# Second-layer attention heads: weight rounding and output rounding moved to ScalarE, query/output square sums by PE transpose plus VectorE reduce, reordered head tails

A Trainium2 kernel in raw Bass, reviewed for correctness before it was run.

## The reference

~~~python
import math
import jax, jax.numpy as jnp
from jax import lax
import numpy as np
D_MODEL = 1024
BATCH = 1
SEQ = 512
DEPTH = 2
N_A_LAYERS = DEPTH // 2
N_B_LAYERS = DEPTH - N_A_LAYERS
SB_HEADS = 16
SB_HEAD_DIM = D_MODEL // SB_HEADS
DIFF_HEAD_DIM = 64
DIFF_HEADS = D_MODEL // (2 * DIFF_HEAD_DIM)
DIFF_V_DIM = 2 * DIFF_HEAD_DIM
ROPE_THETA = 10000.0
Q_BLOCK = 128
EPS = 1e-6
kernel_name = "yoco_stickbreak_diffattn_hybrid"
def rms_norm(x, g):
    xf = x.astype(jnp.float32)
    y = xf * lax.rsqrt(jnp.mean(xf * xf, axis=-1, keepdims=True) + EPS) * g.astype(jnp.float32)
    return y.astype(x.dtype)
def rope_tables(positions, dim):
    inv_freq = ROPE_THETA ** (-jnp.arange(0, dim, 2, dtype=jnp.float32) / dim)
    ang = positions.astype(jnp.float32)[..., None] * inv_freq
    return jnp.cos(ang), jnp.sin(ang)
def apply_rope(t, cos, sin):
    tf = t.astype(jnp.float32)
    t1, t2 = jnp.split(tf, 2, axis=-1)
    out = jnp.concatenate([t1 * cos - t2 * sin, t2 * cos + t1 * sin], axis=-1)
    return out.astype(t.dtype)
def stick_breaking_attention(q, k, v):
    B, H, S, D = q.shape
    nb = S // Q_BLOCK
    scale = 1.0 / math.sqrt(D)
    qb = q.reshape(B, H, nb, Q_BLOCK, D).transpose(2, 0, 1, 3, 4)
    starts = jnp.arange(nb, dtype=jnp.int32) * Q_BLOCK
    key_pos = jnp.arange(S, dtype=jnp.int32)
    kf = k.astype(jnp.float32)
    vf = v.astype(jnp.float32)
    def block(args):
        qblk, t0 = args
        z = jnp.einsum('bhqd,bhkd->bhqk', qblk.astype(jnp.float32), kf) * scale
        tq = t0 + jnp.arange(Q_BLOCK, dtype=jnp.int32)
        strict = key_pos[None, :] < tq[:, None]
        log_1m = jnp.where(strict, jax.nn.log_sigmoid(-z), 0.0)
        suffix = lax.cumsum(log_1m, axis=3, reverse=True) - log_1m
        a = jnp.where(strict, jnp.exp(jax.nn.log_sigmoid(z) + suffix), 0.0)
        return jnp.einsum('bhqk,bhkd->bhqd', a, vf)
    out = lax.map(block, (qb, starts))
    return out.transpose(1, 2, 0, 3, 4).reshape(B, H, S, D)
def differential_attention(q, k, v, lam):
    B, H, _, S, Dh = q.shape
    nb = S // Q_BLOCK
    scale = 1.0 / math.sqrt(Dh)
    qb = q.reshape(B, H, 2, nb, Q_BLOCK, Dh).transpose(3, 0, 1, 2, 4, 5)
    starts = jnp.arange(nb, dtype=jnp.int32) * Q_BLOCK
    key_pos = jnp.arange(S, dtype=jnp.int32)
    kf = k.astype(jnp.float32)
    vf = v.astype(jnp.float32)
    def block(args):
        qblk, t0 = args
        s = jnp.einsum('bhcqd,bhckd->bhcqk', qblk.astype(jnp.float32), kf) * scale
        tq = t0 + jnp.arange(Q_BLOCK, dtype=jnp.int32)
        causal = key_pos[None, :] <= tq[:, None]
        p = jax.nn.softmax(jnp.where(causal, s, -jnp.inf), axis=-1)
        a = p[:, :, 0] - lam * p[:, :, 1]
        return jnp.einsum('bhqk,bhke->bhqe', a, vf)
    out = lax.map(block, (qb, starts))
    return out.transpose(1, 2, 0, 3, 4).reshape(B, H, S, 2 * Dh)
def stick_breaking_layer(x, norm_g, w_in, w_out):
    B, S, _ = x.shape
    h = rms_norm(x, norm_g)
    q, k, v, gate = jnp.split(h @ w_in, 4, axis=-1)
    def heads(t):
        return t.reshape(B, S, SB_HEADS, SB_HEAD_DIM).transpose(0, 2, 1, 3)
    o = stick_breaking_attention(heads(q), heads(k), heads(v))
    o = o.transpose(0, 2, 1, 3).reshape(B, S, D_MODEL).astype(x.dtype)
    return (jax.nn.silu(gate) * o) @ w_out
def shared_kv(x, kv_norm_g, w_kv, k_norm_g, cos, sin):
    B, S, _ = x.shape
    h = rms_norm(x, kv_norm_g)
    k, v = jnp.split(h @ w_kv, 2, axis=-1)
    k = k.reshape(B, S, DIFF_HEADS, 2, DIFF_HEAD_DIM)
    k = apply_rope(rms_norm(k, k_norm_g), cos[:, :, None, None, :], sin[:, :, None, None, :])
    k = k.transpose(0, 2, 3, 1, 4)
    v = v.reshape(B, S, DIFF_HEADS, DIFF_V_DIM).transpose(0, 2, 1, 3)
    return k, v
def diff_layer(x, k, v, norm_g, w_in, q_norm_g, lam_params, subln_g, w_out, layer_idx, cos, sin):
    B, S, _ = x.shape
    h = rms_norm(x, norm_g)
    q, gate = jnp.split(h @ w_in, 2, axis=-1)
    q = q.reshape(B, S, DIFF_HEADS, 2, DIFF_HEAD_DIM)
    q = apply_rope(rms_norm(q, q_norm_g), cos[:, :, None, None, :], sin[:, :, None, None, :])
    q = q.transpose(0, 2, 3, 1, 4)
    lam_init = 0.8 - 0.6 * math.exp(-0.3 * layer_idx)
    lf = lam_params.astype(jnp.float32)
    lam = jnp.exp(jnp.sum(lf[0] * lf[1])) - jnp.exp(jnp.sum(lf[2] * lf[3])) + lam_init
    o = differential_attention(q, k, v, lam)
    o = rms_norm(o, subln_g) * (1.0 - lam_init)
    o = o.transpose(0, 2, 1, 3).reshape(B, S, D_MODEL).astype(x.dtype)
    return (jax.nn.silu(gate) * o) @ w_out
def setup_inputs(seed: int = 0) -> dict:
    key = jax.random.key(seed)
    ks = jax.random.split(key, 16)
    d = D_MODEL
    s_in = d ** -0.5
    x = jax.random.normal(ks[0], (BATCH, SEQ, d), jnp.float32)
    positions = jnp.broadcast_to(jnp.arange(SEQ, dtype=jnp.int32)[None, :], (BATCH, SEQ))
    a_norm_g = 1.0 + 0.02 * jax.random.normal(ks[1], (N_A_LAYERS, d), jnp.float32)
    a_w_in = jax.random.normal(ks[2], (N_A_LAYERS, d, 4 * d), jnp.float32) * s_in
    a_w_out = jax.random.normal(ks[3], (N_A_LAYERS, d, d), jnp.float32) * s_in
    kv_norm_g = 1.0 + 0.02 * jax.random.normal(ks[4], (d,), jnp.float32)
    w_kv = jax.random.normal(ks[5], (d, 2 * d), jnp.float32) * s_in
    k_norm_g = 1.0 + 0.02 * jax.random.normal(ks[6], (DIFF_HEAD_DIM,), jnp.float32)
    b_norm_g = 1.0 + 0.02 * jax.random.normal(ks[7], (N_B_LAYERS, d), jnp.float32)
    b_w_in = jax.random.normal(ks[8], (N_B_LAYERS, d, 2 * d), jnp.float32) * s_in
    b_q_norm_g = 1.0 + 0.02 * jax.random.normal(ks[9], (N_B_LAYERS, DIFF_HEAD_DIM), jnp.float32)
    b_lambda = 0.1 * jax.random.normal(ks[10], (N_B_LAYERS, 4, DIFF_HEAD_DIM), jnp.float32)
    b_subln_g = 1.0 + 0.02 * jax.random.normal(ks[11], (N_B_LAYERS, DIFF_V_DIM), jnp.float32)
    b_w_out = jax.random.normal(ks[12], (N_B_LAYERS, d, d), jnp.float32) * s_in
    return {"x": x, "positions": positions, "a_norm_g": a_norm_g, "a_w_in": a_w_in,
            "a_w_out": a_w_out, "kv_norm_g": kv_norm_g, "w_kv": w_kv, "k_norm_g": k_norm_g,
            "b_norm_g": b_norm_g, "b_w_in": b_w_in, "b_q_norm_g": b_q_norm_g,
            "b_lambda": b_lambda, "b_subln_g": b_subln_g, "b_w_out": b_w_out}
def reference(x, positions, a_norm_g, a_w_in, a_w_out, kv_norm_g, w_kv, k_norm_g,
              b_norm_g, b_w_in, b_q_norm_g, b_lambda, b_subln_g, b_w_out):
    cos, sin = rope_tables(positions, DIFF_HEAD_DIM)
    k_shared = None
    v_shared = None
    for layer in range(DEPTH):
        if layer < N_A_LAYERS:
            x = x + stick_breaking_layer(x, a_norm_g[layer], a_w_in[layer], a_w_out[layer])
        else:
            if layer == N_A_LAYERS:
                k_shared, v_shared = shared_kv(x, kv_norm_g, w_kv, k_norm_g, cos, sin)
            j = layer - N_A_LAYERS
            x = x + diff_layer(x, k_shared, v_shared, b_norm_g[j], b_w_in[j], b_q_norm_g[j],
                               b_lambda[j], b_subln_g[j], b_w_out[j], layer, cos, sin)
    return x
_drawn_inputs = setup_inputs
def setup_inputs(seed=0):
    import zlib
    import numpy as np
    out = dict(_drawn_inputs(seed))
    spreads = {}
    factors = {'a_norm_g': 3.975,
     'kv_norm_g': 5.715,
     'k_norm_g': 7.019,
     'b_norm_g': 5.723,
     'b_q_norm_g': 7.319,
     'b_subln_g': 23.052}
    for name, (base, spread) in spreads.items():
        noise = np.random.default_rng([zlib.crc32(name.encode()), seed]).standard_normal(out[name].shape)
        drawn = base * np.exp(spread * noise) if base else spread * noise
        out[name] = __import__('jax').numpy.asarray(drawn.astype(out[name].dtype))
    for name, factor in factors.items():
        out[name] = (out[name] * factor).astype(out[name].dtype)
    return out
~~~

## The kernel before

This version passed the check below.

Parts that the change does not touch are left out, as marked.

~~~python
import math
from contextlib import ExitStack
import numpy as np
import concourse.bass as bass
from concourse import mybir
P = 128
SEQ = 512
D = 1024
TT = SEQ // P
KT = D // P
DH = 64
EPS = 1e-6
THETA = 10000.0
LAM_INIT = 0.8 - 0.6 * math.exp(-0.3 * 1)
MASKED = -1e30
NO_SIGN = 0x7FFFFFFF
SCALE = 1.0 / math.sqrt(DH)
HALF = 512
F32 = mybir.dt.float32
F32R = mybir.dt.float32r
I32 = mybir.dt.int32
ACT = mybir.ActivationFunctionType
ALU = mybir.AluOpType
AX = mybir.AxisListType
STRIP = {0: (0, 512), 1: (512, 384), 3: (896, 128), 2: (1024, 256)}
QSTRIP = {i: STRIP[TT - 1 - i] for i in range(TT)}
BANKS = [(0, 512), (512, 512), (1024, 256)]
BANK_STRIPS = [[0], [1, 3], [2]]
CAUSAL = 1280
BANK_B = {(c, b): 2 * b + c for c in (0, 1) for b in range(3)}
RING_A, RING_B = 6, 4
G_V = 0
G_QK0 = 14
G_BODY = 20
G_GLAST = G_BODY + 6 * 7
G_OUT = G_GLAST + 2
N_A = G_OUT + 16
H_KV = N_A
H_Q0 = H_KV + 28
H_Q1 = H_KV + 34
H_BODY = H_KV + 36
H_GATES = H_BODY + 4 * 6
H_OUT = H_GATES + 4
N_ALL = H_OUT + 16
assert N_A == 80 and N_ALL == 160
def slot_of(g):
    return (g + 2) % RING_A if g < N_A else (g - N_A) % RING_B
def v_slab(n):
    return G_V + n + (4 if G_V + n >= G_QK0 else 0)
def kv_slab(n):
    return H_KV + n + (2 if H_KV + n >= H_Q0 else 0)
BUSY_A, BUSY_B = 30, 14
SPLITS_B = [(0, 0), (1, 0), (0, 1), (2, 0), (1, 1), (3, 0), (2, 1), (3, 1),
            *((k, to) for k in range(4, KT) for to in (0, 1))]
ACT_HI = [*(v_slab(n) for n in range(RING_A, 16)), *range(G_OUT + RING_A, G_OUT + 16),
          *(kv_slab(n) for n in range(RING_B, 32)), *range(H_OUT + RING_B, H_OUT + 16)]
R_A, R_B, R_K, R_Q0 = 1, 2, 3, 5
R_HEAD = R_Q0 + 1
OUT_BANK_A = [7, 6, 1, 2, 3, 4, 5, 0]
EARLY = RING_A
V_BY_ACT = 6
OUT_BANK_B = [6, 1, 3, 5, 2, 4, 0, 7]
OUT_ORDER_B = [0, 1, 2, 3, 4, 5, 6, 8, 7, 9, 10, 11, 12, 13, 14, 15]
def ring(g):
    return RING_A if g < N_A else RING_B
def loads_of(g):
    s = slot_of(g)
    n = sum(1 for x in range(min(g + 1, N_A)) if slot_of(x) == s)
    return n + sum(1 for x in range(N_A, g + 1) if slot_of(x) == s)
class Steps:
    def __init__(self, eng, sem):
        self.eng, self.sem, self.n, self.off = eng, sem, 0, 0
    def done(self, ins):
        ins.then_inc(self.sem, 1)
        self.n += 1
        return self.n
    def wait(self, n=None):
        self.eng.wait_ge(self.sem, self.off + (self.n if n is None else n))
    def link(self, ins):
        self.done(ins)
        self.wait()
    def enter(self, i, first, per):
        self.off, self.n0, self.per = (i - first) * per, self.n, per
    def leave(self, rounds):
        assert self.n - self.n0 == self.per, (self.n - self.n0, self.per)
        self.n, self.off = self.n0 + rounds * self.per, 0
def build(nc, x, positions, a_norm_g, a_w_in, a_w_out, kv_norm_g, w_kv, k_norm_g, b_norm_g,
# ... lines 88 to 92 left out
    def sb(name, shape, dt=F32, where=ctx):
        return where.enter_context(nc.sbuf_tensor(name, shape, dt))
    def sem(name):
        return ctx.enter_context(nc.semaphore(name))
    def cols(c0, n):
        return slice(c0, c0 + n)
    xs = sb("xs", [P, TT, D])
# ... lines 100 to 165 left out
    bank = ctx.enter_context(nc.psum_tensor("bank", [P, 8, 512], F32))
# ... lines 167 to 274 left out
    def _(sp_):
        def slab(g, src, i=0, per=0):
# ... lines 277 to 280 left out
            if len(src.shape) == 3:
                dst = dst.rearrange("p (a b) -> p a b", a=src.shape[1])
            sp_.dma_start(dst, src).then_inc(s_wl[s], 16)
        def block_slabs(g, w, c0, i=0, per=0):
            for kh in (0, 1):
                slab(g + kh, w[:, 4 * kh:4 * kh + 4, bass.ds(c0, P)], i, per)
        def bulk_slabs(g, w, c0, which=range(2 * KT)):
            for n in which:
                slab(g + n, w[:, n % KT, cols(c0 + n // KT * HALF, HALF)])
# ... lines 290 to 337 left out
    def _(pool):
# ... lines 339 to 351 left out
        nc.gpsimd.affine_select(out=g32[:, 2 * P:3 * P], in_=big, compare_op=ALU.is_gt, fill=0.0, base=0,
                                pattern=[[1, P]], channel_multiplier=-1)
        nc.gpsimd.memset(ones_c, 1.0)
        st.link(nc.gpsimd.memset(sel, 0.0))
        st.link(nc.gpsimd.memset(sel[0:DH, 0:1], 1.0))
        nc.gpsimd.memset(sel[DH:P, 1:2], 1.0).then_inc(s_cst, 1)
        pool.wait_ge(s_cst, 1)
        def waited():
            pool.sem_inc(s_pw, 1)
        def split(g, i=0, per=0):
            s, prior = slot_of(g), g - ring(g)
            if g in ACT_HI:
                pool.wait_ge(s_whia, ACT_HI.index(g) + 1)
                nc.gpsimd.tensor_tensor(w_lo[s][:, :], w_raw[s][:, :], w_hi[s][:, :].bitcast(F32),
                                        ALU.subtract).then_inc(s_w, 1)
                return
            if per:
                pool.wait_ge(s_wl[s], i * 16 + 16 * loads_of(g))
            else:
                pool.wait_ge(s_wl[s], 16 * loads_of(g))
            if prior >= 0:
                pool.wait_ge(s_wu, i * per + (prior + 1))
            waited()
            nc.gpsimd.tensor_copy(w_hi[s][:, :], w_raw[s][:, :]).then_inc(s_whi, 1)
            pool.wait_ge(s_whi, i * per + (g + 1 - sum(a < g for a in ACT_HI)))
            nc.gpsimd.tensor_tensor(w_lo[s][:, :], w_raw[s][:, :], w_hi[s][:, :].bitcast(F32),
                                    ALU.subtract).then_inc(s_w, 1)
        def values_a(p):
            pool.wait_ge(s_pv, p)
            split_pair([v32[:, :, bass.ds(p * P + DH * h, DH)] for h in (0, 1)])
        def split_pair(src):
            waited()
            for h in (0, 1):
                ins = nc.gpsimd.tensor_copy(va_parts[0][h], src[h])
            st.link(ins)
            waited()
            for h in (0, 1):
                ins = nc.gpsimd.tensor_tensor(va_parts[1][h], src[h], va_parts[0][h].bitcast(F32), ALU.subtract)
            ins.then_inc(s_v, 1)
        def split_v(src, dhi, dlo):
            waited()
# ... lines 393 to 395 left out
        for g in range(G_BODY + 2):
            split(g)
        pool.wait_ge(s_vk, V_BY_ACT)
        pool.wait_ge(s_vkd, 2)
        split_pair([v32[:, :, cols(DH * h, DH)] for h in (0, 1)])
        for g in range(G_BODY + 2, G_BODY + 12):
            split(g)
        with pool.Fori(1, KT - 2) as i:
            st.enter(i, 1, 1)
            values_a(i)
            pool.wait_ge(s_sl, i * 6 + 3)
            for j in range(6):
                split(G_BODY + 6 + j, i, 6)
            st.leave(KT - 3)
        values_a(KT - 2)
        pool.wait_ge(s_sl, (KT - 2) * 6 + 3)
        split(G_GLAST)
        split(G_GLAST + 1)
# ... lines 414 to 420 left out
        def key(h):
            pool.wait_ge(s_z, h * 6 + 48)
            split_v(k32[:, bass.ds(h, 1), :].rearrange("p a n -> p (a n)"), k_hi[:, :], k_lo[:, :])
        def value(h):
            pool.wait_ge(s_pv, h + KT)
            split_v(v32[:, :, bass.ds(h * P, P)], vb_hi[:, :, :], vb_lo[:, :, :])
        pool.wait_ge(s_kc, KT)
        split_v(k32[:, 0, :], k_hi[:, :], k_lo[:, :])
        for g in range(H_BODY, H_BODY + 4):
            split(g)
        key(1)
        pool.wait_ge(s_cm, 1)
        split(H_BODY + 4)
        split(H_BODY + 5)
        pool.wait_ge(s_vk, V_BY_ACT + 16)
        split_v(v32[:, :, 0:P], vb_hi[:, :, :], vb_lo[:, :, :])
        split(H_BODY + 6)
        split(H_BODY + 7)
        with pool.Fori(1, KT - 3) as i:
            st.enter(i, 1, 2)
            key(i + 1)
            pool.wait_ge(s_cm, i + 1)
            split(H_BODY + 4, i, 4)
            split(H_BODY + 5, i, 4)
# ... lines 445 to 448 left out
        key(KT - 2)
        pool.wait_ge(s_cm, KT - 2)
        split(H_GATES)
        split(H_GATES + 1)
# ... lines 453 to 455 left out
        key(KT - 1)
        pool.wait_ge(s_cm, KT - 1)
        split(H_OUT)
        split(H_OUT + 1)
# ... lines 460 to 466 left out
    def _(pe):
# ... lines 468 to 564 left out
        def attend_a(p, h, o):
# ... lines 566 to 568 left out
            for j in range(TT):
                seg = cols(*STRIP[j])
                for w in (hi, lo):
                    mm = pe.matmul(o[:, j * P:SEQ], va[:, j, h, :], w[h][:, seg], start=(j == 0 and w is hi),
                                   stop=(j == TT - 1 and w is lo), skip_group_check=True)
            mm.then_inc(s_pv if h else s_pa, 1)
        def pair(p, first=False):
            scores_a(p)
            if not first:
# ... lines 578 to 628 left out
        def turn_keys(n):
# ... lines 630 to 632 left out
            for hd in range(4):
                tr = pe.transpose(bank[6 + n % 2][:, cols(hd * P, P)], kc[:, n % 2, cols(hd * P, P)], ident[:, :])
            tr.then_inc(s_kt, 1)
        def sums(q=None, o=None):
            if q is not None:
                pe.wait_ge(s_qq, q + 1)
            if o is not None:
                pe.wait_ge(s_ot, o + 1)
            for i in range(TT):
                if q is not None:
                    mm = pe.matmul(bank[7][:, 2 * i:2 * i + 2], qsq[:, cols(i * P, P)], sel,
                                   start=(i == 0), stop=(i == TT - 1), skip_group_check=True)
                if o is not None:
                    mm = pe.matmul(bank[7][:, 8 + i:9 + i], osq[:, cols(i * P, P)], ones_c,
                                   start=(q is None and i == 0), stop=(i == TT - 1), skip_group_check=True)
            mm.then_inc(s_sum, 1)
        turn_after = {12: 0, 13: 1, 15: 2, 16: 3, 20: 4, 21: 5, 22: 6, 24: 7}
        for grp in range(4):
            for k in range(KT):
                if grp == 0:
                    pe.wait_ge(s_h, split_no(1, k, 0))
                elif k == 0:
                    pe.wait_ge(s_h, 3 * KT)
                if kv_slab(grp * KT + k) == H_Q0 + 2:
                    pe.wait_ge(s_kc, KT)
                    project(H_Q0, h1_hi, h1_lo, bank[6][:, :])
                bulk_step(kv_slab(grp * KT + k), 4 * grp, k, h2_hi, h2_lo, s_vk, V_BY_ACT)
                if kv_slab(grp * KT + k) == H_Q0 + 2:
                    sums(q=0)
                if grp == 0 and k < 4:
                    turn_input(k + 4, k + 5, 1, split_no(1, k, 1))
                if grp * KT + k in turn_after:
                    turn_keys(turn_after[grp * KT + k])
        def scores_b(h, first):
            pe.wait_ge(s_qk, h + (2 * KT + 1))
            pe.wait_ge(s_v, KT + 1 if first else h * 2 + KT)
            for c in (1, 0):
                for b in range(3):
                    if c == 0 and not first:
                        pe.wait_ge(s_al, h * 3 + (46 + b))
                    mask(bank[BANK_B[c, b]][:, :], (3 * P, 2 * P, P)[b], len(BANK_STRIPS[b]), P, mask_b)
            for b in range(3):
                for j in BANK_STRIPS[b]:
                    i = TT - 1 - j
                    at, n = STRIP[j][0] - BANKS[b][0], STRIP[j][1]
                    for step, (q, k) in enumerate(((q_hi, k_hi), (q_hi, k_lo), (q_lo, k_hi))):
                        for c in (0, 1):
                            rows = slice(DH * c, DH * c + DH)
                            mm = pe.matmul(bank[BANK_B[c, b]][:, cols(at, n)], q[rows, cols(i * P, P)],
# ... lines 682 to 684 left out
        def o_roots(h):
            pe.wait_ge(s_rb, h + 3)
            for i in range(TT):
                tr = pe.transpose(bank[7][:, cols(i * P, P)], means[:, 20 + i:21 + i].to_broadcast([P, P]),
                                  ident[:, :])
            tr.then_inc(s_or, 1)
        def turn_probs(h):
            pe.wait_ge(s_cm, h + 1)
            for b in range(3):
                for j in BANK_STRIPS[b]:
                    for i in range(j, TT):
                        c = STRIP[j][0] - BANKS[b][0] + (i - j) * P
                        tr = pe.transpose(bank[BANK_B[0, b]][:, cols(c, P)],
                                          pr[0][:, cols(QSTRIP[i][0] + j * P, P)], ident[:, :])
                tr.then_inc(s_tr, 1)
        def attend_b(h, values, o=bank[7]):
            pe.wait_ge(s_v, values)
# ... lines 702 to 707 left out
            mm.then_inc(s_pv, 1)
        def attend_before(h, n_before):
            if n_before == 2:
                pe.wait_ge(s_og, h + (KT - 1))
            else:
                pe.wait_ge(s_rq, R_HEAD)
            attend_b(h - 1, h * 2 + (KT + 1))
        def head(h, n_before):
            if n_before:
                scores_b(h, False)
            def roots():
                if n_before == 2:
                    o_roots(h - 2)
            def sum_and_turn():
                sums(h + 1, h - 1 if n_before else None)
                turn_probs(h)
            if n_before:
                pe.wait_ge(s_gc, h + KT)
                pe.wait_ge(s_ga, h + KT)
            project(H_BODY, h1_hi, h1_lo, bank[6][:, :], h, 4, between=roots)
            if n_before:
                attend_before(h, n_before)
            pe.wait_ge(s_qcp, h + 3)
            project(H_BODY + 2, h1_hi, h1_lo, bank[6][:, :], h, 4, between=sum_and_turn)
        def early_tile(t, steps=range(RING_B)):
            for k in steps:
                pe.wait_ge(s_o, KT + k + 1)
                bulk_step(H_OUT + k, 0, k, h2_hi, h2_lo, banks_of=OUT_BANK_B, tiles=(t,))
        def first_scores():
            pe.wait_ge(s_vk, V_BY_ACT + 16)
            scores_b(0, True)
        pe.wait_ge(s_rq, R_Q0)
        project(H_Q1, h1_hi, h1_lo, bank[7][:, :], between=first_scores)
        pe.wait_ge(s_qcp, 1)
        head(0, 0)
        head(1, 1)
        with pe.Fori(2, KT - 2) as i:
            head(i, 2)
        h = KT - 2
        scores_b(h, False)
        pe.wait_ge(s_gc, h + KT)
        pe.wait_ge(s_ga, h + KT)
        project(H_GATES, h1_hi, h1_lo, bank[6][:, :], between=lambda: o_roots(h - 2))
        attend_before(h, 2)
        def sum_and_turn_last():
            sums(h + 1, h - 1)
            turn_probs(h)
        pe.wait_ge(s_gc, h + KT + 1)
        pe.wait_ge(s_ga, h + KT + 1)
        project(H_GATES + 2, h1_hi, h1_lo, bank[6][:, :], between=sum_and_turn_last)
        scores_b(KT - 1, False)
        pe.wait_ge(s_gc, 2 * KT)
        pe.wait_ge(s_ga, 2 * KT)
        early_tile(0, range(2))
        o_roots(KT - 3)
        early_tile(0, range(2, RING_B))
        attend_before(KT - 1, 2)
        pe.wait_ge(s_pe, 8 * KT - 6)
# ... lines 766 to 772 left out
        bulk_step(H_OUT + 4, 0, 4, h2_hi, h2_lo, banks_of=OUT_BANK_B)
        pe.wait_ge(s_og, 2 * KT - 1)
        sums(o=KT - 1)
        pe.wait_ge(s_o, 2 * KT - 2)
# ... lines 777 to 787 left out
    def _(act):
        A = nc.scalar.activation
        def squares(n, t, half):
            if n == 0:
                act.wait_ge(s_x[t], 16)
            else:
                act.wait_ge(s_x2, half * TT + t + 1)
            A(v32[:, t, cols(half * HALF, HALF)], xs[:, t, cols(half * HALF, HALF)], ACT.Square,
              accum_out=ssx[:, half * TT + t:half * TT + t + 1]).then_inc(s_sq, 1)
        def norm_last_rows(n):
            act.wait_ge(s_rx, n + 1)
            for half in (0, 1):
                seg = cols(half * HALF, HALF)
                A(v32[:, TT - 1, seg], xs[:, TT - 1, seg], ACT.Copy, scale=rx[:, TT - 1:TT]).then_inc(s_xa, 1)
        def slab_hi(g):
            s = slot_of(g)
            act.wait_ge(s_wl[s], 16 * loads_of(g))
            act.wait_ge(s_wu, g - ring(g) + 1)
            A(w_hi[s][:, :], w_raw[s][:, :], ACT.Copy).then_inc(s_whia, 1)
        def root(src, dst, n, i=0, per=0):
            act.wait_ge(s_rq, i * per + n)
            A(dst, src, ACT.Ln).then_inc(s_rl, 1)
            act.wait_ge(s_rl, i * per + n)
            A(dst, dst, ACT.Exp, scale=-0.5).then_inc(s_ry, 1)
        def split_input(n, k, to):
            act.wait_ge(s_tp, n * KT + k + 1)
            if to:
                act.wait_ge(s_h, split_no(1, k, 0))
            g, dst = (0, h1_hi) if n == 0 else ((1, h2_hi), (2, h1_hi))[to]
            A(dst[:, k, :], bank[4 + k % 4][:, :], ACT.Copy, scale=gain[:, g, k:k + 1]).then_inc(s_hh, 1)
        nc.scalar.preload_act_table_set("natural_log_exp_and_others")
        for t in range(TT):
# ... lines 820 to 823 left out
        def load_params():
            with nc.allow_non_contiguous_dma(reason="small parameters, one column per feature tile"):
# ... lines 826 to 828 left out
                for c in (0, 1):
                    nc.scalar.dma_start(gq_c[DH * c:DH * c + DH, :], b_q_norm_g.rearrange("o d -> d o")).then_inc(s_par, 16)
                for c in range(4):
                    nc.scalar.dma_start(freq_c[32 * c:32 * c + 32, :],
# ... lines 833 to 845 left out
        def q_hi_a(used):
            act.wait_ge(s_wu, used)
            A(q_hi[:, :], bank[7][:, :], ACT.Copy, scale=SCALE).then_inc(s_qkh, 1)
        def k_hi_a(used):
            act.wait_ge(s_wu, used)
            A(k_hi[:, :], bank[6][:, :], ACT.Copy).then_inc(s_qkh, 1)
        def values_a(n):
            bulk_tile(act, v_slab((n // TT + 1) * KT - 1) + 1, n)
            A(v32[:, n % TT, cols(n // TT * HALF, HALF)], bank[n % 6][:, :], ACT.Copy).then_inc(s_vk, 1)
        for n in (10, 11, 12):
            slab_hi(v_slab(n))
# ... lines 857 to 873 left out
        def gate_copy(used, g=g32):
            act.wait_ge(s_wu, used)
            A(g[:, :], bank[6][:, :], ACT.Copy).then_inc(s_gc, 1)
        def gate_log(n, e=ge):
            act.wait_ge(s_ga, n)
# ... lines 879 to 884 left out
        def gate_abs_a(n, e=ge):
            A(e[:, :], bank[6][:, :], ACT.Abs).then_inc(s_ga, 1)
        def pair(p, first=False, last=False):
            def ab(m):
                act.wait_ge(s_z, p * 6 + (in_pe_order(m) + 1))
# ... lines 890 to 960 left out
        def bulk_copy(n):
            bulk_tile(act, kv_slab((n // TT + 1) * KT - 1) + 1, 4 * TT + n)
            dst = kraw if n < 8 else v32
            A(dst[:, n % TT, cols((n % 8) // TT * HALF, HALF)], bank[n % 6][:, :], ACT.Copy).then_inc(s_vk, 1)
        def keys_turned(n):
            act.wait_ge(s_kt, n + 1)
            A(k32[:, cols(4 * (n // TT), 4), cols(n % TT * P, P)],
              bank[6 + n % 2][:, :].rearrange("p (a b) -> p a b", a=4), ACT.Copy).then_inc(s_kc, 1)
        def key_square(n):
            if n >= 2:
                act.wait_ge(s_kred, n - 1)
            act.wait_ge(s_vk, V_BY_ACT + n + 1)
            A(ksq[:, n % 2, :], kraw[:, n % TT, cols(n // TT * HALF, HALF)], ACT.Square).then_inc(s_ksq, 1)
        def q_copy(n, used, src=bank[6]):
            act.wait_ge(s_wu, used)
            act.wait_ge(s_qct, n - 1)
            act.wait_ge(s_qq, n - 1)
            A(q32[:, :], src[:, :], ACT.Copy).then_inc(s_qcp, 1)
        def q_square(n):
            act.wait_ge(s_qcp, n)
            act.wait_ge(s_sum, n - 1)
            A(qsq[:, :], q32[:, :], ACT.Square).then_inc(s_qq, 1)
        def q_round(h):
            act.wait_ge(s_q32, h + 1)
            A(q_hi[:, :], qc[:, :], ACT.Copy).then_inc(s_qkh, 1)
        def kv_hi(*ns):
            for n in ns:
# ... lines 988 to 1026 left out
        kv_hi(28, 29)
        act.wait_ge(s_wu, H_Q0 + 2)
        A(q32[:, :], bank[6][:, :], ACT.Copy).then_inc(s_qcp, 1)
        act.wait_ge(s_qcp, 1)
        A(qsq[:, :], q32[:, :], ACT.Square).then_inc(s_qq, 1)
        kv_hi(30, 31)
        q_round(0)
        root(means[:, 0:8], means[:, 12:20], R_Q0)
        for n in range(12, 16):
            bulk_copy(n)
        def gate_copies(h, used, free=None, g=g32, e=ge):
            if free is not None:
                act.wait_ge(s_si, free)
            gate_copy(used, g)
            gate_abs_a(h + (KT + 1), e)
        def gate_parts(h, used):
            gate_copies(h, used, h + KT)
            gate_log(h + (KT + 1))
        def head(h, first=False, gate=None, q_used=None, q_next=True, later=None):
            if gate is not None:
                gate_parts(h - 1, gate)
            elif later is not None and h == KT - 1:
                gate_copies(h, later, 2 * KT - 2)
                gate_exp(h + KT, ge_7)
                gate_log(h + (KT + 1))
            for b, strips in enumerate(((3,), (2, 0), (1,))):
                act.wait_ge(s_nb, h * 3 + (b + 1))
                for i in strips:
                    for c in (0, 1):
                        at, w = QSTRIP[i]
                        A(pr[c][:, cols(at, w)], bank[BANK_B[c, b]][:, cols(at - BANKS[b][0], w)], ACT.Exp,
                          bias=tiny[:, 8 + 2 * i + c:9 + 2 * i + c], scale=means[:, 12 + 2 * i + c:13 + 2 * i + c],
                          accum_out=tiny[:, 16 + 2 * i + c:17 + 2 * i + c]).then_inc(s_pe, 1)
                if b == 0 and q_next and not first:
                    q_square(h + 2)
                if b == 1 and gate is not None:
                    gate_exp(h + KT)
                if b == 1 and later is not None and h == KT - 2:
                    gate_copies(h, later, None, g32_7, ge_7)
                if b == 1 and first:
                    q_copy(2, H_Q1 + 2, bank[7])
                    q_square(2)
            if q_used is not None:
                q_copy(h + 3, q_used)
            if later is not None and h == KT - 2:
                output_square(h - 1)
            if q_next:
                act.wait_ge(s_z, h * 6 + 54)
                q_round(h + 1)
            if later is not None and h == KT - 2:
                gate_log(h + (KT + 1), ge_7)
            elif not first:
                output_square(h - 1)
            if later is not None and h == KT - 1:
                gate_exp(h + KT + 1)
            c0, c1 = mean_cols(first, not q_next)
            root(means[:, c0:c1], means[:, 12 + c0:12 + c1], R_HEAD, h, 1)
            for b in range(3):
                act.wait_ge(s_tr, h * 3 + (b + 1))
                A(at_hi[:, cols(*BANKS[b])], bank[BANK_B[0, b]][:, 0:BANKS[b][1]], ACT.Copy).then_inc(s_ah, 1)
        def output_square(h, o=bank[7]):
            act.wait_ge(s_pv, h + (KT + 1))
            A(osq[:, :], o[:, :], ACT.Square).then_inc(s_oq, 1)
        head(0, first=True, q_used=H_BODY + 2)
        with act.Fori(1, KT - 2) as i:
            head(i, gate=i * 4 + H_BODY, q_used=i * 4 + (H_BODY + 2))
        head(KT - 2, gate=H_GATES, later=H_GATES + 2)
        head(KT - 1, q_next=False, later=H_GATES + 4)
        output_square(KT - 1, bank[0])
        slab_hi(H_OUT + 4)
        slab_hi(H_OUT + 5)
        root(means[:, 8:12], means[:, 20:24], R_HEAD + KT)
        for g in range(H_OUT + 6, N_ALL):
            slab_hi(g)
    @block.vector
    def _(dve):
        st = Steps(dve, s_ds)
        V = nc.vector
        TS, TTN, STT = V.tensor_scalar, V.tensor_tensor, V.scalar_tensor_tensor
# ... lines 1106 to 1116 left out
        def norm_rows(n):
            dve.wait_ge(s_sq, 8 * n + 8)
            st.link(TTN(tiny[:, 0:4], ssx[:, 0:4], ssx[:, 4:8], ALU.add))
            TS(tiny[:, 0:4], tiny[:, 0:4], 1.0 / D, EPS, ALU.mult, ALU.add).then_inc(s_rq, 1)
            newton(tiny[:, 0:4], tiny[:, 4:8], tiny[:, 8:12], rx, R_A + n).then_inc(s_rx, 1)
            dve.wait_ge(s_rx, n + 1)
            for half in (0, 1):
                seg = cols(half * HALF, HALF)
                for t in range(TT - 1):
                    TS(v32[:, t, seg], xs[:, t, seg], rx[:, t:t + 1], None, ALU.mult).then_inc(s_xn, 1)
        def split_input(n, k, to):
            dve.wait_ge(s_hh, split_no(n, k, to))
# ... lines 1129 to 1141 left out
        def gate_abs(n):
            dve.wait_ge(s_gc, n)
            TS(ge[:, :].bitcast(I32), g32[:, :].bitcast(I32), NO_SIGN, None, ALU.bitwise_and).then_inc(s_ga, 1)
        def gate_log(n, g=g32, e=ge):
            dve.wait_ge(s_gl, n)
# ... lines 1147 to 1151 left out
        def kept(p):
            return (v[:, bass.ds(p, 1), :].rearrange("p a n -> p (a n)") for v in (h2_hi, h2_lo))
        def keep_hi(p, n):
            dve.wait_ge(s_og, n)
            dhi, dlo = kept(p)
            V.tensor_copy(dhi, og[:, :]).then_inc(s_oh, 1)
        def keep_lo(p, n):
            dve.wait_ge(s_oh, n)
            dhi, dlo = kept(p)
            TTN(dlo, og[:, :], dhi.bitcast(F32), ALU.subtract).then_inc(s_o, 1)
        def keep_output(p, n):
            keep_hi(p, n)
            keep_lo(p, n)
        def sum_output(p, h, o):
            main = slice(DH * h, DH * h + DH)
            dve.wait_ge(s_cor, p * 2 + (h + 1))
            TTN(osum[main, :], o[main, :], cor[main, :], ALU.add).then_inc(s_os, 1)
        def finish(p, o0, o1):
            sum_output(p, 0, o0)
            sum_output(p, 1, o1)
            dve.wait_ge(s_os, p * 2 + 2)
            dve.wait_ge(s_si, p + 1)
            TTN(og[:, :], osum[:, :], silu[:, :], ALU.mult).then_inc(s_og, 1)
        def pair(p, first=False, last=False):
            def soft(m):
                seg = cols(*BANKS[m % 3])
# ... lines 1178 to 1242 left out
        st.link(TS(absr.bitcast(I32), ang.bitcast(I32), NO_SIGN, None, ALU.bitwise_and))
        TS(absr, absr, -1.0, math.pi / 2.0, ALU.mult, ALU.add).then_inc(s_sin, 1)
        lam4 = lam_r.rearrange("p (a b d) -> p a b d", a=2, b=2)
        lam_p2 = lam_p.rearrange("p (a d) -> p a d", a=2)
        st.link(TTN(lam_p2, lam4[:, :, 0, :], lam4[:, :, 1, :], ALU.mult))
        V.tensor_reduce(lam_s[:, 0:2], lam_p2, AX.X, ALU.add).then_inc(s_sin, 1)
        TS(gsub, gsub, 1.0 - LAM_INIT, None, ALU.mult)
        for c in range(4):
# ... lines 1251 to 1276 left out
        def add_residual(g, m, half, banks_of=range(8)):
            for n in range(half * TT, half * TT + TT):
                t, seg = n % TT, cols(n // TT * HALF, HALF)
                bulk_tile(dve, g + (n // TT + 1) * KT, m + n)
                TTN(xs[:, t, seg], bank[banks_of[n]][:, :], xs[:, t, seg], ALU.add).then_inc(s_x2, 1)
        add_residual(G_OUT, 2 * TT, 0, OUT_BANK_A)
        add_residual(G_OUT, 2 * TT, 1, OUT_BANK_A)
        norm_rows(1)
        for k, to in SPLITS_B:
            split_input(1, k, to)
        def comps(v):
            return v.rearrange("p (a d) -> p a d", d=DH)
        for half in (0, 1):
            for t in range(TT):
                n = half * TT + t
                dve.wait_ge(s_ksq, n + 1)
                V.tensor_reduce(tiny[:, cols(8 * t, 8)], comps(ksq[:, n % 2, :]), AX.X, ALU.add).then_inc(s_kred, 1)
            dve.wait_ge(s_kred, half * TT + TT)
            TS(tiny[:, 0:32], tiny[:, 0:32], 1.0 / DH, EPS, ALU.mult, ALU.add).then_inc(s_rq, 1)
            st.link(newton(tiny[:, 0:32], tiny[:, 32:64], tiny[:, 64:96], tiny[:, 0:32], R_K + half))
            for t in range(TT):
# ... lines 1298 to 1307 left out
                st.link(last)
                TTN(kc[:, n % 2, :], kc[:, n % 2, :], ks[:, :], ALU.add).then_inc(s_kr, 1)
        def q_rotate(n):
            dve.wait_ge(s_qcp, n)
            TTN(qs[:, :], q32[:, :], sg_q[:, :], ALU.mult).then_inc(s_qu, 1)
            TTN(qc[:, :], q32[:, :], cg_q[:, :], ALU.mult).then_inc(s_qct, 1)
        def q_add(n):
            dve.wait_ge(s_qct, n)
            dve.wait_ge(s_qr, n * 64)
            TTN(qc[:, :], qc[:, :], qrot[:, :], ALU.add).then_inc(s_q32, 1)
        def q_low(n):
            dve.wait_ge(s_qkh, n + 16)
            TTN(q_lo[:, :], qc[:, :], q_hi[:, :].bitcast(F32), ALU.subtract).then_inc(s_qk, 1)
        def mean_squares(c0, c1):
            if c0 == 0:
                ins = TS(means[:, 0:8], bank[7][:, 0:8], DH * EPS, None, ALU.add)
            if c1 == 12:
                ins = STT(out=means[:, 8:12], in0=bank[7][:, 8:12], scalar=1.0 / P, op0=ALU.mult, in1=eps_sums,
                          op1=ALU.add)
            ins.then_inc(s_rq, 1)
        def root_newton(c0, c1, n):
            return newton(means[:, c0:c1], means[:, 12 + c0:12 + c1], tiny[:, 32:32 + c1 - c0],
                          means[:, 12 + c0:12 + c1], n)
        def o_scale(h):
            dve.wait_ge(s_or, h + 1)
            TTN(og[:, :], ot[:, :], bank[7][:, :], ALU.mult).then_inc(s_og, 1)
        def o_times_gate(h, o=bank[7]):
            dve.wait_ge(s_pv, h + (KT + 1))
            dve.wait_ge(s_oq, h + 1)
            dve.wait_ge(s_si, h + (KT + 1))
            STT(out=ot[:, :], in0=o[:, :], scalar=gsub, op0=ALU.mult, in1=silu[:, :],
                op1=ALU.mult).then_inc(s_ot, 1)
        def head(h, n_before, q_next=True, q_after=True, gate=True, silu_first=False):
# ... lines 1341 to 1343 left out
            for b in range(3):
# ... lines 1345 to 1350 left out
                if b == 0:
                    dve.wait_ge(s_rb, h + 1)
                STT(out=biases(tiny[:, 8:16], b), in0=biases(tiny[:, 0:8], b), scalar=-1.0, op0=ALU.mult,
                    in1=biases(means[:, 12:20], b), op1=ALU.mult).then_inc(s_nb, 1)
            if n_before == 2:
                o_scale(h - 2)
            if gate:
                gate_log(h + KT)
            def combine(rows, i0, exps):
                part, ratio = tiny[:, 24 + i0:26 + i0], tiny[:, 28 + i0:30 + i0]
                dve.wait_ge(s_pe, h * 8 + exps)
                st.link(V.reciprocal(part, tiny[:, 17 + 2 * i0:21 + 2 * i0:2]))
                st.link(STT(out=ratio, in0=part, scalar=neg_lam, op0=ALU.mult, in1=tiny[:, 16 + 2 * i0:20 + 2 * i0:2],
                            op1=ALU.mult))
                for i in rows:
                    seg = cols(*QSTRIP[i])
                    ins = STT(out=pr[0][:, seg], in0=pr[1][:, seg], scalar=tiny[:, 28 + i:29 + i], op0=ALU.mult,
                              in1=pr[0][:, seg], op1=ALU.add)
                return ins
            combine((3, 2), 2, 4)
            if silu_first:
                gate_silu(h + KT)
            if not n_before:
                q_rotate(2)
            elif q_next:
                q_add(h + 2)
            if gate and not silu_first:
                gate_silu(h + KT)
            combine((0, 1), 0, 8).then_inc(s_cm, 1)
            if not n_before:
                q_add(2)
            if n_before:
                o_times_gate(h - 1)
            if q_next:
                q_low(h + 2)
            if n_before == 2:
                keep_hi(h - 2, h + (KT - 1))
                keep_lo(h - 2, h + (KT - 1))
            if not gate and n_before:
                gate_log(2 * KT)
                gate_silu(2 * KT)
            c0, c1 = mean_cols(not n_before, not q_next)
            dve.wait_ge(s_sum, h + 2)
            mean_squares(c0, c1)
            root_newton(c0, c1, h + R_HEAD).then_inc(s_rb, 1)
            st.link(STT(out=eps_sums, in0=tiny[:, 16:24:2], scalar=EPS, op0=ALU.mult, in1=tiny[:, 16:24:2],
                        op1=ALU.mult))
            for b in range(3):
                dve.wait_ge(s_ah, h * 3 + (48 + b + 1))
                TTN(at_lo[:, cols(*BANKS[b])], bank[BANK_B[0, b]][:, 0:BANKS[b][1]],
                    at_hi[:, cols(*BANKS[b])].bitcast(F32), ALU.subtract).then_inc(s_al, 1)
            if q_after:
                q_rotate(h + 3)
        q_rotate(1)
        dve.wait_ge(s_sum, 1)
        mean_squares(0, 8)
        q_add(1)
        q_low(1)
        root_newton(0, 8, R_Q0).then_inc(s_rb, 1)
        head(0, 0, gate=False)
        head(1, 1)
        with dve.Fori(2, KT - 2) as i:
            st.enter(i, 2, 10)
            head(i, 2)
            st.leave(KT - 4)
        head(KT - 2, 2, q_after=False, silu_first=True)
        gate_log(2 * KT - 1, g32_7, ge_7)
        gate_silu(2 * KT - 1, g32_7, ge_7)
        head(KT - 1, 2, q_next=False, q_after=False, gate=False)
        o_scale(KT - 2)
        keep_hi(KT - 2, 2 * KT - 1)
        o_times_gate(KT - 1, bank[0])
        keep_lo(KT - 2, 2 * KT - 1)
        dve.wait_ge(s_sum, KT + 2)
        mean_squares(8, 12)
        root_newton(8, 12, R_HEAD + KT).then_inc(s_rb, 1)
        o_scale(KT - 1)
        keep_output(KT - 1, 2 * KT)
        add_residual(H_OUT, 8 * TT, 0, OUT_BANK_B)
        add_residual(H_OUT, 8 * TT, 1, OUT_BANK_B)
_INS = ["x", "positions", "a_norm_g", "a_w_in", "a_w_out", "kv_norm_g", "w_kv", "k_norm_g", "b_norm_g",
        "b_w_in", "b_q_norm_g", "b_lambda", "b_subln_g", "b_w_out"]
def kernel(**inputs):
# ... lines 1434 to 1438 left out
    args = [nc.dram_tensor(f"in_{n}", a.shape, mybir.dt.from_np(a.dtype), kind="ExternalInput").ap()
            for n, a in arrays.items()]
    args.append(nc.dram_tensor("out_x", (1, SEQ, D), F32, kind="ExternalOutput").ap())
# ... lines 1442 to 1445 left out
~~~

## The change

The change rebalances the per-head pipeline of the differential-attention layer. ScalarE takes over the high-part rounding of two weight slabs in each of heads 0 to 6 and of the kept attention output, relieving GPSIMD and VectorE. The small ones-vector matmuls for the mean squares become PE transposes into the freed score banks 1 and 3, followed by VectorE reduces. Query copies move earlier, and the root computation moves behind the probability rounding so that the next head's scores can start sooner.

~~~diff
--- before.py
+++ after.py
@@ -52,9 +52,10 @@
 BUSY_A, BUSY_B = 30, 14
 SPLITS_B = [(0, 0), (1, 0), (0, 1), (2, 0), (1, 1), (3, 0), (2, 1), (3, 1),
             *((k, to) for k in range(4, KT) for to in (0, 1))]
 ACT_HI = [*(v_slab(n) for n in range(RING_A, 16)), *range(G_OUT + RING_A, G_OUT + 16),
-          *(kv_slab(n) for n in range(RING_B, 32)), *range(H_OUT + RING_B, H_OUT + 16)]
+          *(kv_slab(n) for n in range(RING_B, 32)),
+          *(H_BODY + 4 * h + n for h in range(1, 8) for n in (0, 1)), *range(H_OUT + RING_B, H_OUT + 16)]
 R_A, R_B, R_K, R_Q0 = 1, 2, 3, 5
 R_HEAD = R_Q0 + 1
 OUT_BANK_A = [7, 6, 1, 2, 3, 4, 5, 0]
 EARLY = RING_A
@@ -360,9 +361,9 @@
             pool.sem_inc(s_pw, 1)
         def split(g, i=0, per=0):
             s, prior = slot_of(g), g - ring(g)
             if g in ACT_HI:
-                pool.wait_ge(s_whia, ACT_HI.index(g) + 1)
+                pool.wait_ge(s_whia, i * 2 + (ACT_HI.index(g) + 1))
                 nc.gpsimd.tensor_tensor(w_lo[s][:, :], w_raw[s][:, :], w_hi[s][:, :].bitcast(F32),
                                         ALU.subtract).then_inc(s_w, 1)
                 return
             if per:
@@ -372,9 +373,9 @@
             if prior >= 0:
                 pool.wait_ge(s_wu, i * per + (prior + 1))
             waited()
             nc.gpsimd.tensor_copy(w_hi[s][:, :], w_raw[s][:, :]).then_inc(s_whi, 1)
-            pool.wait_ge(s_whi, i * per + (g + 1 - sum(a < g for a in ACT_HI)))
+            pool.wait_ge(s_whi, i * (2 if per == 4 else per) + (g + 1 - sum(a < g for a in ACT_HI)))
             nc.gpsimd.tensor_tensor(w_lo[s][:, :], w_raw[s][:, :], w_hi[s][:, :].bitcast(F32),
                                     ALU.subtract).then_inc(s_w, 1)
         def values_a(p):
             pool.wait_ge(s_pv, p)
@@ -645,8 +646,18 @@
                 if o is not None:
                     mm = pe.matmul(bank[7][:, 8 + i:9 + i], osq[:, cols(i * P, P)], ones_c,
                                    start=(q is None and i == 0), stop=(i == TT - 1), skip_group_check=True)
             mm.then_inc(s_sum, 1)
+        def turned_squares(h, o):
+            pe.wait_ge(s_cm, h + 1)
+            pe.wait_ge(s_qq, h + 2)
+            for i in range(TT):
+                tr = pe.transpose(bank[1][:, cols(i * P, P)], qsq[:, cols(i * P, P)], ident[:, :])
+            if o is not None:
+                pe.wait_ge(s_oq, o + 1)
+                for i in range(TT):
+                    tr = pe.transpose(bank[3][:, cols(i * P, P)], osq[:, cols(i * P, P)], ident[:, :])
+            tr.then_inc(s_sum, 1)
         turn_after = {12: 0, 13: 1, 15: 2, 16: 3, 20: 4, 21: 5, 22: 6, 24: 7}
         for grp in range(4):
             for k in range(KT):
                 if grp == 0:
@@ -665,8 +676,10 @@
                     turn_keys(turn_after[grp * KT + k])
         def scores_b(h, first):
             pe.wait_ge(s_qk, h + (2 * KT + 1))
             pe.wait_ge(s_v, KT + 1 if first else h * 2 + KT)
+            if not first:
+                pe.wait_ge(s_rq, h + (R_HEAD - 1))
             for c in (1, 0):
                 for b in range(3):
                     if c == 0 and not first:
                         pe.wait_ge(s_al, h * 3 + (46 + b))
@@ -718,9 +731,9 @@
             def roots():
                 if n_before == 2:
                     o_roots(h - 2)
             def sum_and_turn():
-                sums(h + 1, h - 1 if n_before else None)
+                turned_squares(h, h - 1 if n_before else None)
                 turn_probs(h)
             if n_before:
                 pe.wait_ge(s_gc, h + KT)
                 pe.wait_ge(s_ga, h + KT)
@@ -749,9 +762,9 @@
         pe.wait_ge(s_ga, h + KT)
         project(H_GATES, h1_hi, h1_lo, bank[6][:, :], between=lambda: o_roots(h - 2))
         attend_before(h, 2)
         def sum_and_turn_last():
-            sums(h + 1, h - 1)
+            turned_squares(h, h - 1)
             turn_probs(h)
         pe.wait_ge(s_gc, h + KT + 1)
         pe.wait_ge(s_ga, h + KT + 1)
         project(H_GATES + 2, h1_hi, h1_lo, bank[6][:, :], between=sum_and_turn_last)
@@ -798,12 +811,12 @@
             act.wait_ge(s_rx, n + 1)
             for half in (0, 1):
                 seg = cols(half * HALF, HALF)
                 A(v32[:, TT - 1, seg], xs[:, TT - 1, seg], ACT.Copy, scale=rx[:, TT - 1:TT]).then_inc(s_xa, 1)
-        def slab_hi(g):
+        def slab_hi(g, i=0, per=0):
             s = slot_of(g)
-            act.wait_ge(s_wl[s], 16 * loads_of(g))
-            act.wait_ge(s_wu, g - ring(g) + 1)
+            act.wait_ge(s_wl[s], (i * 16 if per else 0) + 16 * loads_of(g))
+            act.wait_ge(s_wu, i * per + (g - ring(g) + 1))
             A(w_hi[s][:, :], w_raw[s][:, :], ACT.Copy).then_inc(s_whia, 1)
         def root(src, dst, n, i=0, per=0):
             act.wait_ge(s_rq, i * per + n)
             A(dst, src, ACT.Ln).then_inc(s_rl, 1)
@@ -1041,9 +1054,9 @@
             gate_abs_a(h + (KT + 1), e)
         def gate_parts(h, used):
             gate_copies(h, used, h + KT)
             gate_log(h + (KT + 1))
-        def head(h, first=False, gate=None, q_used=None, q_next=True, later=None):
+        def head(h, first=False, gate=None, q_used=None, q_next=True, later=None, slabs=None, keep=True):
             if gate is not None:
                 gate_parts(h - 1, gate)
             elif later is not None and h == KT - 1:
                 gate_copies(h, later, 2 * KT - 2)
@@ -1059,16 +1072,18 @@
                           accum_out=tiny[:, 16 + 2 * i + c:17 + 2 * i + c]).then_inc(s_pe, 1)
                 if b == 0 and q_next and not first:
                     q_square(h + 2)
                 if b == 1 and gate is not None:
+                    if q_used is not None:
+                        q_copy(h + 3, q_used)
                     gate_exp(h + KT)
                 if b == 1 and later is not None and h == KT - 2:
                     gate_copies(h, later, None, g32_7, ge_7)
                 if b == 1 and first:
                     q_copy(2, H_Q1 + 2, bank[7])
                     q_square(2)
-            if q_used is not None:
-                q_copy(h + 3, q_used)
+            if q_used is not None and first:
+                q_copy(3, q_used)
             if later is not None and h == KT - 2:
                 output_square(h - 1)
             if q_next:
                 act.wait_ge(s_z, h * 6 + 54)
@@ -1078,20 +1093,27 @@
             elif not first:
                 output_square(h - 1)
             if later is not None and h == KT - 1:
                 gate_exp(h + KT + 1)
-            c0, c1 = mean_cols(first, not q_next)
-            root(means[:, c0:c1], means[:, 12 + c0:12 + c1], R_HEAD, h, 1)
+            if keep:
+                act.wait_ge(s_og, h + (KT - 1))
+                A(h2_hi[:, bass.ds(h - 2, 1), :].rearrange("p a n -> p (a n)"), og[:, :], ACT.Copy).then_inc(s_oh, 1)
+            if slabs is not None:
+                slab_hi(H_BODY + 4, *slabs)
+                slab_hi(H_BODY + 5, *slabs)
             for b in range(3):
                 act.wait_ge(s_tr, h * 3 + (b + 1))
                 A(at_hi[:, cols(*BANKS[b])], bank[BANK_B[0, b]][:, 0:BANKS[b][1]], ACT.Copy).then_inc(s_ah, 1)
+            c0, c1 = mean_cols(first, not q_next)
+            root(means[:, c0:c1], means[:, 12 + c0:12 + c1], R_HEAD, h, 1)
         def output_square(h, o=bank[7]):
             act.wait_ge(s_pv, h + (KT + 1))
             A(osq[:, :], o[:, :], ACT.Square).then_inc(s_oq, 1)
-        head(0, first=True, q_used=H_BODY + 2)
-        with act.Fori(1, KT - 2) as i:
-            head(i, gate=i * 4 + H_BODY, q_used=i * 4 + (H_BODY + 2))
-        head(KT - 2, gate=H_GATES, later=H_GATES + 2)
+        head(0, first=True, q_used=H_BODY + 2, slabs=(0, 4), keep=False)
+        head(1, gate=H_BODY + 4, q_used=H_BODY + 6, slabs=(1, 4), keep=False)
+        with act.Fori(2, KT - 2) as i:
+            head(i, gate=i * 4 + H_BODY, q_used=i * 4 + (H_BODY + 2), slabs=(i, 4))
+        head(KT - 2, gate=H_GATES, later=H_GATES + 2, slabs=(KT - 2, 4))
         head(KT - 1, q_next=False, later=H_GATES + 4)
         output_square(KT - 1, bank[0])
         slab_hi(H_OUT + 4)
         slab_hi(H_OUT + 5)
@@ -1324,8 +1346,17 @@
             if c1 == 12:
                 ins = STT(out=means[:, 8:12], in0=bank[7][:, 8:12], scalar=1.0 / P, op0=ALU.mult, in1=eps_sums,
                           op1=ALU.add)
             ins.then_inc(s_rq, 1)
+        def turned_means(with_o):
+            st.link(V.tensor_reduce(means[:, 0:8], comps(bank[1][:, :]), AX.X, ALU.add))
+            if with_o:
+                st.link(V.tensor_reduce(means[:, 8:12], bank[3].rearrange("p (t d) -> p t d", d=P), AX.X, ALU.add))
+            ins = TS(means[:, 0:8], means[:, 0:8], DH * EPS, None, ALU.add)
+            if with_o:
+                ins = STT(out=means[:, 8:12], in0=means[:, 8:12], scalar=1.0 / P, op0=ALU.mult, in1=eps_sums,
+                          op1=ALU.add)
+            ins.then_inc(s_rq, 1)
         def root_newton(c0, c1, n):
             return newton(means[:, c0:c1], means[:, 12 + c0:12 + c1], tiny[:, 32:32 + c1 - c0],
                           means[:, 12 + c0:12 + c1], n)
         def o_scale(h):
@@ -1366,14 +1397,14 @@
                     seg = cols(*QSTRIP[i])
                     ins = STT(out=pr[0][:, seg], in0=pr[1][:, seg], scalar=tiny[:, 28 + i:29 + i], op0=ALU.mult,
                               in1=pr[0][:, seg], op1=ALU.add)
                 return ins
+            if not n_before:
+                q_rotate(2)
             combine((3, 2), 2, 4)
             if silu_first:
                 gate_silu(h + KT)
-            if not n_before:
-                q_rotate(2)
-            elif q_next:
+            if q_next and n_before:
                 q_add(h + 2)
             if gate and not silu_first:
                 gate_silu(h + KT)
             combine((0, 1), 0, 8).then_inc(s_cm, 1)
@@ -1383,23 +1414,25 @@
                 o_times_gate(h - 1)
             if q_next:
                 q_low(h + 2)
             if n_before == 2:
-                keep_hi(h - 2, h + (KT - 1))
                 keep_lo(h - 2, h + (KT - 1))
             if not gate and n_before:
                 gate_log(2 * KT)
                 gate_silu(2 * KT)
             c0, c1 = mean_cols(not n_before, not q_next)
             dve.wait_ge(s_sum, h + 2)
-            mean_squares(c0, c1)
-            root_newton(c0, c1, h + R_HEAD).then_inc(s_rb, 1)
-            st.link(STT(out=eps_sums, in0=tiny[:, 16:24:2], scalar=EPS, op0=ALU.mult, in1=tiny[:, 16:24:2],
-                        op1=ALU.mult))
+            if q_next:
+                turned_means(n_before)
+            else:
+                mean_squares(c0, c1)
             for b in range(3):
                 dve.wait_ge(s_ah, h * 3 + (48 + b + 1))
                 TTN(at_lo[:, cols(*BANKS[b])], bank[BANK_B[0, b]][:, 0:BANKS[b][1]],
                     at_hi[:, cols(*BANKS[b])].bitcast(F32), ALU.subtract).then_inc(s_al, 1)
+            root_newton(c0, c1, h + R_HEAD).then_inc(s_rb, 1)
+            st.link(STT(out=eps_sums, in0=tiny[:, 16:24:2], scalar=EPS, op0=ALU.mult, in1=tiny[:, 16:24:2],
+                        op1=ALU.mult))
             if q_after:
                 q_rotate(h + 3)
         q_rotate(1)
         dve.wait_ge(s_sum, 1)
@@ -1409,9 +1442,9 @@
         root_newton(0, 8, R_Q0).then_inc(s_rb, 1)
         head(0, 0, gate=False)
         head(1, 1)
         with dve.Fori(2, KT - 2) as i:
-            st.enter(i, 2, 10)
+            st.enter(i, 2, 12)
             head(i, 2)
             st.leave(KT - 4)
         head(KT - 2, 2, q_after=False, silu_first=True)
         gate_log(2 * KT - 1, g32_7, ge_7)
~~~

## The check

The check is the build for the chip, then a run in the instruction-level simulator with its race detector on. The run must end, and the outputs must be finite and agree with the reference within bounds. The ways it can end:

A. it passes
B. a data race: two accesses to the same memory (SBUF, PSUM or DRAM) that nothing orders, a PSUM bank conflict among them
C. a semaphore race: a wait that different increments can meet, or an increment or clear that is not ordered with a wait and can change what the wait sees
D. deadlock or hang: instructions wait on each other for ever, whether the build finds the cycle, the simulator stops, or the run times out
E. NaN or inf turns up in an output or on the way
F. wrong values: finite, but they differ from the reference by more than the check allows
G. a read of memory that was never written or still holds another tile's data, or an access out of bounds
H. the build refuses the kernel: no space, an operand or instruction that the hardware rules do not allow, or a check of the builder such as low-precision accumulation
I. the chip stops the program with an error

## The review, before the run

**Slab counts.** `ACT_HI` gains 14 slabs: 120, 121, 124, 125, up to 144, 145. ScalarE heads 0 to 6 call `slab_hi(H_BODY + 4, *slabs)` and `slab_hi(H_BODY + 5, *slabs)`, also 14 calls in the same order.
- Pool's `i * 2 + (ACT_HI.index(g) + 1)` advances by 2 per trip, as ScalarE does.
- Its own `s_whi` also grows by 2 per trip, since only slabs +6 and +7 remain there.
- `i * 16` on `s_wl` and `i * per` on `s_wu` match one load and four uses per trip.
- `w_lo` reuse is ordered through `s_wu`, then `s_whia`. Safe.

**Banks 1 and 3.** `turned_squares` waits `s_cm >= h + 1`, which follows all eight exponentials. The next head's masks wait `s_rq >= h + (R_HEAD - 1)`, which follows the previous head's reduces. No overlap.

**Bank 7.** The `s_ot` wait has gone from the middle heads. `o_roots(h - 2)` still waits on `s_rb` from the previous head's Newton step, which VectorE issues after `o_times_gate(h - 2)`. Ordered.

**Reduce layout.** Each 128-column transpose splits into two 64-wide components, so column `2 * i + c` matches the old matmul output. The `osq` transposes give one column per token tile. The two `st.link` calls added take the VectorE trip from 10 to 12, as `st.enter(i, 2, 12)` says. `eps_sums` is still read before it is replaced.

**Query path.** The earlier `q_copy(h + 3)` follows `q_square(h + 2)` on the same engine and waits for `q_rotate(h + 2)`. PE's first projection needs nothing ScalarE does later in that head.

**`s_oh` and the kept output.** Phase A leaves `s_oh` at 8. ScalarE adds one in each of heads 2 to 7, and VectorE's `keep_lo(h - 2, h + (KT - 1))` needs 9 to 14. The counts agree, so order decides.
- In heads 2 to 6, ScalarE reaches the copy after `q_round` and `output_square`. Both depend only on VectorE work issued before `keep_lo`. No cycle.
- Head 7 has a different tail. After `output_square(6)`, ScalarE runs `if later is not None and h == KT - 1: gate_exp(h + KT + 1)`, which is `gate_exp(16)`. Only then does it reach the `if keep:` block that raises `s_oh` to 14.
- VectorE's head 7 runs with `gate=False`. It reaches `keep_lo(5, 14)` first and only afterwards `gate_log(2 * KT)` and `gate_silu(2 * KT)`.

The gate chain alternates engines: ScalarE `gate_log(n)`, VectorE `gate_log(n)` (waiting on `s_gl`), ScalarE `gate_exp(n)`, VectorE `gate_silu(n)`. The body of `gate_exp` is not shown. The abs/log/exp split and the placement in every other head mean it exponentiates what VectorE's `gate_log` wrote, so it must wait for it.

The waits then close in head 7:
- VectorE sits in `keep_lo(5)` with `s_oh` at 13, needing 14.
- ScalarE sits in `gate_exp(16)`, needing VectorE's `gate_log(16)`, which is queued behind that `keep_lo`.

Both engines issue in order, so neither moves. PE then starves on `s_tr`/`s_ah` dependants and the output stores never come. The old code escaped because `keep_hi` and `keep_lo` both ran on VectorE with no ScalarE dependency. Moving the ScalarE copy above `gate_exp`, or VectorE's `gate_log(2 * KT)` above `keep_lo`, would break the cycle.

**Lesser doubts.**
- The tail of PE is hidden. `o_roots(KT - 2)` must come after `turn_probs(KT - 1)`, because Newton now follows `at_lo`.
- The hidden SP order must load the next query slabs before the rotation that ends the head.
- `qsq` and `osq` must be fp32 for the transposes.

All three look likely to hold.

**Least trusted place:** head 7, where ScalarE's `gate_exp(h + KT + 1)` precedes its `s_oh` increment while VectorE's `keep_lo` precedes `gate_log(2 * KT)`.

A 9%, B 2%, C 1%, D 84%, E 0.5%, F 1%, G 0.5%, H 1.5%, I 0.5%

Forecast: D.

## The result

The version deadlocked.

~~~text
DeadlockException: Deadlock detected!
simulate(): machine quiescent with 67 timeline(s) still parked — deadlock:
  core 0 I-1070: parked on SemWait { wait: SyncWait { sync_type: semaphore, id: 112, ant_name: Some("slab_hi_by_act"), wait_mode: sem_ge_imm, wait_value: Some(63), wait_reg: None }, receive_overhead_ns: 35 }
  core 0 I-1072: parked on DeviceAcquire { device: Engine { engine: Pool, component: WAIT_STAGE }, role: OTHER, parts: DeviceParts { mask: 65535, mode: 0 } }
  core 0 I-1074: parked on DeviceAcquire { device: Engine { engine: Pool, component: WAIT_STAGE }, role: OTHER, parts: DeviceParts { mask: 65535, mode: 0 } }
  core 0 I-1076: parked on DeviceAcquire { device: Engine { engine: Pool, component: WAIT_STAGE }, role: OTHER, parts: DeviceParts { mask: 65535, mode: 0 } }
  core 0 I-1078: parked on DeviceAcquire { device: Engine { engine: Pool, component: WAIT_STAGE }, role: OTHER, parts: DeviceParts { mask: 65535, mode: 0 } }
  core 0 I-1080: parked on DeviceAcquire { device: Engine { engine: Pool, component: WAIT_STAGE }, role: OTHER, parts: DeviceParts { mask: 65535, mode: 0 } }
  core 0 I-1082: parked on DeviceAcquire { device: Engine { engine: Pool, component: WAIT_STAGE }, role: OTHER, parts: DeviceParts { mask: 65535, mode: 0 } }
  core 0 I-1084: parked on DeviceAcquire { device: Engine { engine: Pool, component: WAIT_STAGE }, role: OTHER, parts: DeviceParts { mask: 65535, mode: 0 } }
  core 0 I-1086: parked on DeviceAcquire { device: Engine { engine: Pool, component: WAIT_STAGE }, role: OTHER, parts: DeviceParts { mask: 65535, mode: 0 } }
  core 0 I-3501: parked on DeviceAcquire { device: Engine { engine: PE, component: WAIT_STAGE }, role: OTHER, parts: DeviceParts { mask: 65535, mode: 0 } }
  core 0 I-3501: parked on SemWait { wait: SyncWait { sync_type: semaphore, id: 141, ant_name: Some("weights_split"), wait_mode: sem_ge_imm, wait_value: Some(70), wait_reg: None }, receive_overhead_ns: 29 }
  core 0 I-3502: parked on DeviceAcquire { device: Engine { engine: PE, component: WAIT_STAGE }, role: OTHER, parts: DeviceParts { mask: 65535, mode: 0 } }
  core 0 I-3503: parked on DeviceAcquire { device: Engine { engine: PE, component: WAIT_STAGE }, role: OTHER, parts: DeviceParts { mask: 65535, mode: 0 } }
  core 0 I-3505: parked on DeviceAcquire { device: Engine { engine: PE, component: WAIT_STAGE }, role: OTHER, parts: DeviceParts { mask: 65535, mode: 0 } }
  core 0 I-3506: parked on DeviceAcquire { device: Engine { engine: PE, component: WAIT_STAGE }, role: OTHER, 
~~~

## The repair

A later version passed the same check. Against the failing version:

~~~diff
--- before.py
+++ after.py
@@ -1086,23 +1086,23 @@
             if later is not None and h == KT - 2:
                 output_square(h - 1)
             if q_next:
                 act.wait_ge(s_z, h * 6 + 54)
                 q_round(h + 1)
             if later is not None and h == KT - 2:
                 gate_log(h + (KT + 1), ge_7)
             elif not first:
                 output_square(h - 1)
-            if later is not None and h == KT - 1:
-                gate_exp(h + KT + 1)
             if keep:
                 act.wait_ge(s_og, h + (KT - 1))
                 A(h2_hi[:, bass.ds(h - 2, 1), :].rearrange("p a n -> p (a n)"), og[:, :], ACT.Copy).then_inc(s_oh, 1)
+            if later is not None and h == KT - 1:
+                gate_exp(h + KT + 1)
             if slabs is not None:
                 slab_hi(H_BODY + 4, *slabs)
                 slab_hi(H_BODY + 5, *slabs)
             for b in range(3):
                 act.wait_ge(s_tr, h * 3 + (b + 1))
                 A(at_hi[:, cols(*BANKS[b])], bank[BANK_B[0, b]][:, 0:BANKS[b][1]], ACT.Copy).then_inc(s_ah, 1)
             c0, c1 = mean_cols(first, not q_next)
             root(means[:, c0:c1], means[:, 12 + c0:12 + c1], R_HEAD, h, 1)
         def output_square(h, o=bank[7]):
~~~

## Which parts matter

Each of these was run through the same check:

- only the part of the repair at lines 1095 to 1096 (from `if later is not None and h == KT - 1:`) of the failing version: deadlocked, as before
- only the part of the repair at lines 1100 to 1100 (from `if slabs is not None:`) of the failing version: deadlocked, as before

## Why

The fault is the order of two steps in the tail of head 7 (`KT - 1`), where ScalarE and VectorE each stand behind a wait that only the other can meet.

**VectorE, head 7 in code order**
- `head(KT - 1, 2, q_next=False, q_after=False, gate=False)` runs `o_scale(h - 2)`, which brings `s_og` to 14. The two `combine` calls and `o_times_gate(h - 1)` follow.
- Next comes `keep_lo(h - 2, h + (KT - 1))`, which waits for `s_oh` to reach 14.
- Only after that come `gate_log(2 * KT)` and `gate_silu(2 * KT)`.

**ScalarE, head 7 in code order**
- After the exponentials it runs `output_square(h - 1)`.
- Next is `gate_exp(h + KT + 1)`, which is `gate_exp(16)`.
- Only after that does the `if keep:` block copy `og` into `h2_hi` and increment `s_oh`. `keep` defaults to True in this call.

**Arithmetic.** `s_oh` stands at 8 when the heads begin. ScalarE now adds one in each of heads 2 to 7, so it stands at 13 when head 7 starts and the missing increment is head 7's own.

**The cycle.** VectorE waits in `keep_lo(5, 14)` for the ScalarE copy. The copy sits behind `gate_exp(16)`, which needs the result of VectorE's `gate_log(16)`, queued behind `keep_lo`. The body of `gate_exp` is left out, so its wait on VectorE is inferred from the gate chain and from the repair.

Before the change, `keep_hi` ran on VectorE just ahead of `keep_lo`, so no ScalarE step stood between them. Heads 2 to 6 escape because there VectorE's `gate_log` precedes `keep_lo`.

**The message.** `ACT_HI` holds 10 + 10 + 28 + 14 = 62 entries before `H_OUT + 4`, so Pool's wait for 63 on `slab_hi_by_act` is `split(H_OUT + 4)`. ScalarE rounds that slab only after `head(KT - 1)` and `output_square(KT - 1, bank[0])`. Pool issues in order and had passed 62, so ScalarE had finished head 6's slabs. It stopped between there and `slab_hi(H_OUT + 4)`, a stretch that contains head 7. PE's wait on `weights_split` (`s_al`) at 70 is for head 7's first `at_lo` block, which VectorE issues only after `keep_lo`. Pool and PE are therefore victims.

**The repair.** It moves the two `gate_exp` lines below the `if keep:` block. The copy's own wait is for `s_og` at 14, which VectorE raises in head 7 ahead of `keep_lo`. `s_oh` reaches 14, `keep_lo` and `gate_log(16)` run, and `gate_exp(16)` follows. This cures the cycle by order and does not merely silence the check.

The two hunks are one move, and the part runs show that neither half is enough. Inserting the lower call alone leaves the first `gate_exp` ahead of the copy, so the cycle stays. Deleting the upper call alone leaves no `gate_exp(16)` at all, so `gate_silu(16)` plausibly starves. The messages of those two runs are not shown.

Every other line of the change stays in the passing version: the added `ACT_HI` slabs, `turned_squares`, `turned_means`, the moved `root`, the earlier `q_copy`. None of them caused the deadlock.

**Not settled.** The printed text ends before any ScalarE or VectorE entry, so the two ends of the cycle come from the code.

## On a chip

Yes: the cycle lies in the program order and semaphore waits of two engines, not in a rule of the checker, so the chip should hang in the same way until the execute times out. This rests on the code and on the Trainium skill, "Debugging Trainium Hangs", which gives an unsatisfiable set of semaphore waits as a cause of kernel hangs; the kernel was not run on a chip.

## The review in hindsight

The review was right, in letter and in cause. The deciding step was refusing to stop at "The counts agree, so order decides" and then taking head 7 apart from heads 2 to 6. It set `gate_exp(16)` ahead of the `s_oh` increment on ScalarE, and `keep_lo(5, 14)` ahead of `gate_log(2 * KT)` on VectorE. It said openly that the body of `gate_exp` is not shown. Its first suggested cure, moving the ScalarE copy above `gate_exp`, is the order that passed. Its second, moving VectorE's `gate_log(2 * KT)` above `keep_lo`, was not run.

The review said PE "starves on `s_tr`/`s_ah` dependants", and the one PE wait printed is on `weights_split` (`s_al`), which VectorE raises only after waiting on `s_ah`. Pool's stop at `split(H_OUT + 4)`, through ScalarE's later `slab_hi` calls, was a consequence it did not trace. This does not affect the verdict.

## What to carry to other kernels

When a step moves from one in-order engine to another, list what stands ahead of it in the new queue and what stands behind its waiter in the old one. If anything ahead of the step needs something behind the waiter, the two engines block each other even though every semaphore count agrees. Check the first and last trips on their own, since their flags can reorder the body: here heads 2 to 6 were sound and only the peeled last head closed the cycle.
